# A change to a kernel

A Trainium2 kernel in Tile. Each change is traced through the code before it is run; then its result is given, and at the end why.

## The inputs

From the reference program:

~~~python
D_MODEL = 1024
BATCH = 1
SEQ = 2048
DEPTH = 1
HEAD_DIM = 64
A_HEADS = 6
A_WIDTH = A_HEADS * HEAD_DIM
DILATED_PATTERNS = ((128, 1), (512, 4), (2048, 16))
B_HEADS = 6
B_NOPE = 64
B_ROPE = 32
B_VDIM = 64
Q_RANK = 192
KV_RANK = 128
B_WIDTH = B_HEADS * B_VDIM
ROPE_THETA = 10000.0
QBLOCK = 128
C_GROUPS = 4
C_GROUP_DIM = 64
C_WIDTH = C_GROUPS * C_GROUP_DIM
CHUNK = 128
MIX_WIDTH = A_WIDTH + B_WIDTH + C_WIDTH
D_FF = 4 * D_MODEL
ALPHA = (2 * DEPTH) ** 0.25
BETA = (8 * DEPTH) ** -0.25
EPS = 1e-5
NEG_INF = -1e30
OFF_CQ = 3 * A_WIDTH
OFF_CKV = OFF_CQ + Q_RANK
OFF_KPE = OFF_CKV + KV_RANK
OFF_U = OFF_KPE + B_ROPE
OFF_V = OFF_U + C_WIDTH
P_IN = OFF_V + C_WIDTH
kernel_name = 'hybrid_dilated_mla_sgu_deepnorm_encoder'
_first_inputs = setup_inputs
_narrow_inputs = setup_inputs
~~~

The reference program's inputs, by name, type and shape:

~~~text
x: float32 [1, 2048, 1024]
w_in: float32 [1, 1024, 2016]
q_norm: float32 [1, 192]
w_q_up: float32 [1, 192, 576]
kv_norm: float32 [1, 128]
w_kv_up: float32 [1, 128, 768]
sgu_ln_g: float32 [1, 256]
sgu_ln_b: float32 [1, 256]
sgu_w: float32 [1, 4, 128, 128]
sgu_b: float32 [1, 4, 128]
mix_norm: float32 [1, 1024]
w_out: float32 [1, 1024, 1024]
ln1_g: float32 [1, 1024]
ln1_b: float32 [1, 1024]
w_ff1: float32 [1, 1024, 4096]
b_ff1: float32 [1, 4096]
w_ff2: float32 [1, 4096, 1024]
b_ff2: float32 [1, 1024]
ln2_g: float32 [1, 1024]
ln2_b: float32 [1, 1024]
~~~

## The kernel

This version passes the check below. Parts that the changes do not touch are left out, as marked.

~~~python
import math
from contextlib import ExitStack
import numpy as np
import concourse.bass as bass
import concourse.tile as tile
from concourse import mybir
from concourse._compat import with_exitstack
from concourse.masks import make_identity
F32 = mybir.dt.float32
F32R = mybir.dt.float32r
AF = mybir.ActivationFunctionType
ALU = mybir.AluOpType
AX = mybir.AxisListType
PSUM = bass.MemoryType.PSUM
DRAM = bass.MemoryType.DRAM
S = 2048
DM = 1024
DFF = 4096
P = 128
NH = 6
HD = 64
EPS = 1e-5
ALPHA = 2.0 ** 0.25
TB = 512
NB = S // TB
NT = S // P
KD = DM // P
SLOPES = [float(np.float32(2.0 ** (-8.0 * (i + 1) / NH))) for i in range(NH)]
DILS = (1, 4, 16)
BIG = 1e30
def f(ap):
    return ap.bitcast(F32)
@with_exitstack
def hybrid_layer(ctx: ExitStack, tc: tile.TileContext, a):
    nc = tc.nc
    act, dve, pool, pe, sp = nc.scalar, nc.vector, nc.gpsimd, nc.tensor, nc.sync
    cpool = ctx.enter_context(tc.tile_pool(name="const", bufs=1))
    dpool = ctx.enter_context(tc.tile_pool(name="scratch", bufs=1, space=DRAM))
    ident = cpool.tile([P, P], F32, name="ident")
    make_identity(nc, ident)
    ones = cpool.tile([P, 2], F32, name="ones")
# ... lines 42 to 62 stand in the diff
        pe.matmul(ps, wh, xl, start=False, stop=last)
    def rstd(sp_pool, out, var, n, scale, tag):
        t = sp_pool.tile([P, 16], F32, tag=tag, name=tag)
        dve.tensor_scalar(t[:, :n], var, scale, EPS, ALU.mult, ALU.add)
        pool.tensor_tensor(out, t[:, :n], mhalf[:, :n], op=ALU.pow)
    def bcast(ap, n=P):
        return ap.to_broadcast([n, ap.shape[-1]])
    def projection():
        with ExitStack() as es:
            wp = es.enter_context(tc.tile_pool(name="p1w", bufs=2))
            xp = es.enter_context(tc.tile_pool(name="p1x", bufs=2))
            up = es.enter_context(tc.tile_pool(name="p1u", bufs=1))
            op = es.enter_context(tc.tile_pool(name="p1o", bufs=2))
            pp = es.enter_context(tc.tile_pool(name="p1p", bufs=6, space=PSUM))
            p2 = es.enter_context(tc.tile_pool(name="p1q", bufs=1, space=PSUM))
            wsh = up.tile([P, 4, P], F32R, name="wsh")
            wsl = up.tile([P, 4, P], F32R, name="wsl")
            lng = up.tile([P, 256], F32, name="lng")
            lnb = up.tile([P, 256], F32, name="lnb")
            bs = up.tile([P, 4], F32, name="bs")
            gains = up.tile([P, 3], F32, name="gains")
# ... lines 84 to 88 left out
                wsr = wp.tile([P, 4, P], F32, tag="wmr", name="wsr")
# ... lines 90 to 92 left out
            def load_x(b):
                xh = xp.tile([P, KD, TB], F32R, tag="xh", name=f"xh{b}")
                xl = xp.tile([P, KD, TB], F32R, tag="xl", name=f"xl{b}")
                for q in range(4):
                    xr = xp.tile([P, 2, TB], F32, tag="xr", name=f"xr{b}_{q}")
                    dma(xr, a["xT"][:, 2 * q:2 * q + 2, b * TB:(b + 1) * TB])
                    act.copy(xh[:, 2 * q:2 * q + 2], xr)
                    dve.tensor_tensor(xl[:, 2 * q:2 * q + 2], xr, f(xh[:, 2 * q:2 * q + 2]), op=ALU.subtract)
                return xh, xl
            def load_wf(nm, src, w=1024, two=False):
                wr = wp.tile([P, 1024], F32, tag="wfr", name=f"wfr{nm}")
                if two:
                    dma(wr[0:64, :w], src)
                    dma(wr[64:128, :w], src)
                else:
                    dma(wr[:, :w], src)
                wh = wp.tile([P, 1024], F32R, tag="wfh", name=f"wfh{nm}", bufs=3)
                wl = wp.tile([P, 1024], F32R, tag="wfl", name=f"wfl{nm}", bufs=3)
                act.copy(wh[:, :w], wr[:, :w])
                pool.tensor_tensor(wl[:, :w], wr[:, :w], f(wh[:, :w]), op=ALU.subtract)
                return wh, wl
            def load_wm(nm, w):
                wh = wp.tile([P, KD, 512], F32R, tag="wmh", name=f"wmh_{nm}", bufs=1)
                wl = wp.tile([P, KD, 512], F32R, tag="wml", name=f"wml_{nm}", bufs=1)
                for k in range(KD):
                    wr = wp.tile([P, 512], F32, tag="wmr", name=f"wmr_{nm}{k}")
                    dma(wr[:, :w], a[nm][:, k])
# ... lines 120 to 132 stand in the diff
                def feature(i, b, xb, w):
                    tb = slice(b * TB, (b + 1) * TB)
                    ps = pp.tile([P, TB], F32, tag="mm", name=f"psf{i}_{b}")
                    for k in range(KD):
# ... lines 137 to 150 stand in the diff
                        ws.append(load_wf("0", a["wf"][0]))
                    xs.append(load_x(b))
                    if b == 2 * hf:
                        for i in (1, 2):
                            ws.append(load_wf(f"{i}", a["wf"][i]))
                    sq = [feature(i, b, xs[-1], ws[i]) for i in range(3)]
                    for t in range(4):
                        col = (b % 2) * 4 + t
                        tk = slice(t * P, (t + 1) * P)
                        pe.matmul(ssq[:, 0, col:col + 1], sq[0][:, tk], ones[:, 0:1], start=True, stop=False)
                        pe.matmul(ssq[:, 0, col:col + 1], sq[1][0:64, tk], ones[0:64, 0:1], start=False, stop=True)
                        pe.matmul(ssq[:, 1, col:col + 1], sq[2][:, tk], ones[:, 0:1], start=True, stop=True)
                rr = op.tile([P, 2, 8], F32, tag="rr", name=f"rr{hf}")
                for g, n in ((0, 192), (1, 128)):
                    rstd(op, rr[:, g], ssq[:, g], 8, 1.0 / n, f"rst{g}")
                    dma(r_d[hf][g:g + 1, :].rearrange("o (n p) -> (o p) n", p=P), rr[:, g])
# ... lines 167 to 169 left out
                U = up.tile([P, 8, 256], F32, tag="U", name=f"U{hf}")
                V = up.tile([P, 8, 256], F32, tag="V", name=f"V{hf}")
                mv = op.tile([P, 8, 2], F32, tag="mv", name=f"mv{hf}")
                for i in range(8):
                    xb, tk = xs[i // 4], slice((i % 4) * P, (i % 4 + 1) * P)
                    ps = pp.tile([P, TB], F32, tag="mm", name=f"psuv{hf}_{i}")
# ... lines 176 to 182 left out
                def gate_norm():
# ... lines 184 to 187 left out
                    for j in range(8):
                        dve.tensor_scalar(V[:, j], V[:, j], mv[:, j, 0:1], rv[:, j:j + 1], ALU.subtract, ALU.mult)
                        dve.tensor_tensor(V[:, j], V[:, j], lng, op=ALU.mult)
                        pool.tensor_tensor(V[:, j], V[:, j], lnb, op=ALU.add)
                    for j in range(0, 8, 2):
                        act.copy(vh[:, j:j + 2], V[:, j:j + 2])
                        pool.tensor_tensor(vl[:, j:j + 2], V[:, j:j + 2], f(vh[:, j:j + 2]), op=ALU.subtract)
                    return vh, vl
                def gate_mix(vh, vl):
                    for g in range(4):
                        gs = slice(g * 64, (g + 1) * 64)
                        ps = pp.tile([P, TB], F32, tag="mm", name=f"psc{hf}_{g}")
                        pv = ps.rearrange("p (n c) -> p n c", c=64)
                        mm3(pv, wsh[:, g], wsl[:, g], vh[:, :, gs], vl[:, :, gs], True, True)
                        dve.scalar_tensor_tensor(U[:, :, gs], pv, bs[:, g:g + 1], U[:, :, gs], ALU.add, ALU.mult)
                    sc = op.tile([P, 8], F32, tag="sc", name=f"sc{hf}")
                    for j in range(8):
                        jk = op.tile([P, TB], F32, tag="rb", name=f"jk{hf}_{j}")
                        dve.tensor_tensor_reduce(jk[:, :256], U[:, j], U[:, j], 1.0, 0.0, ALU.mult, ALU.add, sc[:, j:j + 1])
                    rc = op.tile([P, 8], F32, tag="rc", name=f"rc{hf}")
                    rstd(op, rc, sc, 8, 1.0 / 256, "rst1")
                    for j in range(8):
                        dve.tensor_scalar(U[:, j], U[:, j], rc[:, j:j + 1], None, ALU.mult)
                def gate_out():
                    for ft in range(2):
                        for q in range(2):
# ... lines 214 to 306 stand in the diff
                        feature(i, 2 * hf + b, xs[b], w)
                    if i == 3:
                        cn = norm_latents()
# ... lines 310 to 316 stand in the diff
                        gate_out()
                wh, wl = load_wm("wva", 384)
                for i in range(8):
                    xb, tk = xs[i // 4], slice((i % 4) * P, (i % 4 + 1) * P)
# ... lines 321 to 331 stand in the diff
        kp = es.enter_context(tc.tile_pool(name="mk", bufs=1))
        qp = es.enter_context(tc.tile_pool(name="mq", bufs=3))
        ep = es.enter_context(tc.tile_pool(name="me", bufs=3))
        fp = es.enter_context(tc.tile_pool(name="mf", bufs=1))
        dp = es.enter_context(tc.tile_pool(name="md", bufs=3, space=DRAM))
        p_av = es.enter_context(tc.tile_pool(name="mav", bufs=1, space=PSUM))
# ... lines 338 to 362 stand in the diff
        def max_to(s, lim):
            kh = K[s["h"] % 2][0]
            while s["c"] < lim:
                c = s["c"]
                qt, kc = c // 4, c % 4
                ps = p_mx.tile([P, TB], F32, tag="mx", name=f"mx{s['h']}_{s['b']}_{c}")
                pe.matmul(ps, s["QH"][0:96, qt * P:(qt + 1) * P], kh[0:96, kc * TB:(kc + 1) * TB], start=True, stop=True)
                dve.tensor_reduce(s["m16"][:, qt, kc:kc + 1], ps, AX.X, ALU.max)
                s["c"] = c + 1
                if c == 15:
                    m4 = qp.tile([P, 4], F32R, tag="m4", name=f"m4{s['h']}_{s['b']}")
                    dve.tensor_reduce(m4, s["m16"], AX.X, ALU.max, negate=True)
                    mr = dp.tile([1, TB], F32, tag="mr", name=f"mr{s['h']}_{s['b']}")
                    dma(mr.rearrange("o (n p) -> (o p) n", p=P), f(m4))
                    dma(f(s["QH"][96:97, :]), mr)
        def score(s, kt):
            h, b = s["h"], s["b"]
            kk = slice(kt * P, (kt + 1) * P)
            kh, kl = K[h % 2]
            nm = f"{h}_{b}_{kt}"
            if kt == 0:
                s["ac"] = p_ac.tile([P, TB], F32, tag="ac", name=f"ac{nm}")
            st = p_st.tile([P, TB], F32, tag="st", name=f"st{nm}")
            pe.matmul(st, kl[0:96, kk], s["QH"][0:96], start=True, stop=False)
            pe.matmul(st, kh[0:96, kk], s["QL"][0:96], start=False, stop=False)
            pe.matmul(st, kh[0:97, kk], s["QH"][0:97], start=False, stop=True)
            pr = ep.tile([P, TB], F32, tag="pr", name=f"pr{nm}")
# ... lines 390 to 408 left out
        def finish(s):
# ... lines 410 to 412 left out
            act.copy(acs, s["ac"])
            a1 = fp.tile([64, TB], F32, tag="a1", name=f"a1{nm}")
            act.copy(a1, s["av"][64:128])
            y = fp.tile([64, TB], F32, tag="y", name=f"y{nm}", bufs=2)
            dve.tensor_tensor(y, s["av"][0:64], a1, op=ALU.add)
            rc = fp.tile([P, 4], F32, tag="rc", name=f"rc{nm}")
            rb = fp.tile([64, TB], F32, tag="rbc", name=f"rbc{nm}", bufs=2)
            def den():
# ... lines 421 to 426 left out
                dma(rb, bcast(rd, 64))
            def store():
                pool.tensor_tensor(y, y, rb, op=ALU.mult)
                r0 = (h % 2) * 64
                dma(y_d[3 + h // 2][r0:r0 + 64, b * TB:(b + 1) * TB], y)
            due.append([2, den])
            due.append([6, store])
        def tick():
            for e in due:
                e[0] -= 1
# ... lines 437 to 447 stand in the diff
            cur = ahead.pop(i)
            nxt = None
            for kt in range(NT):
                queue.append(score(cur, kt))
                if i == 0:
# ... lines 453 to 464 stand in the diff
                yield
        for e in queue:
            value(*e)
            tick()
        while due:
            tick()
    def dilated(es, p_st, p_mx):
        qp = es.enter_context(tc.tile_pool(name="aq", bufs=2))
        ep = es.enter_context(tc.tile_pool(name="ae", bufs=3))
        fp = es.enter_context(tc.tile_pool(name="af", bufs=1))
        dp = es.enter_context(tc.tile_pool(name="ad", bufs=2, space=DRAM))
# ... lines 476 to 481 stand in the diff
            s = dict(h=h)
# ... lines 483 to 509 stand in the diff
        def tok(ap, d, r, i0, n):
            if d == 1:
                return ap[:, i0:i0 + n]
            return ap[:, r + i0 * d:r + (i0 + n - 1) * d + 1:d]
        def tiles(p):
            d = DILS[p]
            L = S // d
            out = []
            for r in range(d):
                for n in range(L // P):
                    w0, w1 = max(0, n * P - 64), min(L, n * P + 192)
                    out.append((r, n, w0, w1 - w0, w0 - (n * P - 64)))
            return out
        units = []
        for p in range(3):
            ts_ = tiles(p)
            g = 4 if p == 2 else 2
            for u in range(0, len(ts_), g):
                units.append((p, ts_[u:u + g], u))
        NU = len(units)
        def max_to(s, lim):
            while s["u"] < lim:
                u = s["u"]
                p, tl, base = units[u]
                d = DILS[p]
                ps = p_mx.tile([P, TB], F32, tag="mx", name=f"amx{s['h']}_{u}")
                pitch = TB // len(tl)
                for j, (r, n, w0, w, o) in enumerate(tl):
                    pe.matmul(ps[:, j * pitch:j * pitch + w], tok(s["QA"][0:64], d, r, n * P, P),
                              tok(s["KA"][0:64], d, r, w0, w), start=True, stop=True)
                for j, (r, n, w0, w, o) in enumerate(tl):
                    col = {0: n, 1: n * 4 + r, 2: r}[p]
                    jk = ep.tile([P, 256], F32, tag="jk", name=f"jk{s['h']}_{u}_{j}", bufs=1)
                    dve.tensor_tensor_reduce(jk[:, :w], ps[:, j * pitch:j * pitch + w], s["bias"][p][:, o:o + w],
                                             1.0, -3e38, ALU.add, ALU.max, s["mc"][:, p, col:col + 1])
                s["u"] = u + 1
                if s["u"] == NU:
                    max_done(s)
        def max_done(s):
# ... lines 549 to 555 left out
            mm = qp.tile([P, 16], F32R, tag="mm", name=f"mm{h}")
# ... lines 557 to 568 left out
        def av_parts(p, tl):
            out = []
            for j, (r, n, w0, w, o) in enumerate(tl):
                if p == 0:
                    a0 = w0
                    while a0 < w0 + w:
                        bk = (a0 + 64) // TB
                        a1 = min(w0 + w, (bk + 1) * TB - 64)
                        out.append((bk, a0 - (bk * TB - 64), j, a0 - w0, a1 - a0))
                        a0 = a1
                elif p == 1:
                    out.append((r, w0, j, 0, w))
                else:
                    out.append((r // 4, (r % 4) * P, j, 0, w))
            return out
        sched = []
        for u, (p, tl, base) in enumerate(units):
            for part in av_parts(p, tl):
                sched.append((u, p) + part)
        first, last = {}, {}
        for i, e in enumerate(sched):
            first.setdefault((e[1], e[2]), i)
            last[(e[1], e[2])] = i
        def score(s, u):
            p, tl, base = units[u]
            d = DILS[p]
            h = s["h"]
            pitch = TB // len(tl)
            nm = f"{h}_{u}"
            st = p_st.tile([P, TB], F32, tag="st", name=f"ast{nm}")
            for j, (r, n, w0, w, o) in enumerate(tl):
                cs_ = slice(j * pitch, j * pitch + w)
# ... lines 601 to 607 stand in the diff
                rng = [(0, TB)]
                dve.tensor_tensor(tt.rearrange("p (j w) -> p j w", w=P), st.rearrange("p (j w) -> p j w", w=P),
                                  b[:, None, 64:192].to_broadcast([P, 4, P]), op=ALU.add)
            elif ws == [256, 256]:
                rng = [(0, TB)]
                dve.tensor_tensor(tt.rearrange("p (j w) -> p j w", w=256), st.rearrange("p (j w) -> p j w", w=256),
                                  b[:, None, :].to_broadcast([P, 2, 256]), op=ALU.add)
            else:
                rng = []
                for j, (r, n, w0, w, o) in enumerate(tl):
                    rng.append((j * pitch, j * pitch + w))
                    dve.tensor_tensor(tt[:, j * pitch:j * pitch + w], st[:, j * pitch:j * pitch + w], b[:, o:o + w], op=ALU.add)
                if ws[0] == 256:
                    rng = [(0, pitch + ws[1])]
            for x0, x1 in rng:
                act.activation(pr[:, x0:x1], tt[:, x0:x1], AF.Exp, scale=0.125)
            return pr
        def value(s, u, pr):
            h = s["h"]
            for i, (uu, p, bk, c0, j, x0, w) in enumerate(sched):
                if uu != u:
                    continue
                key = (p, bk)
# ... lines 631 to 637 stand in the diff
                    if p == 0:
                        t0 = max(0, bk * TB - 64)
                        t1 = min(S, bk * TB + 448)
                        act.copy(acc[:, t0:t1], src[0:65, t0 - (bk * TB - 64):t1 - (bk * TB - 64)])
                    elif p == 1:
                        dst = tok(acc, 4, bk, 0, 512)
                        dve.tensor_tensor(dst, src[0:65], dst, op=ALU.add)
                    else:
                        dst = acc.rearrange("p (i r) -> p r i", r=16)[:, 4 * bk:4 * bk + 4, :]
                        dve.tensor_tensor(dst, src[0:65].rearrange("p (r i) -> p r i", r=4), dst, op=ALU.add)
        def finish(s):
            h, acc = s["h"], s["acc"]
            dd = dp.tile([1, S], F32, tag="dd", name=f"dd{h}")
            dma(dd, acc[64:65, :])
            dc = fp.tile([P, 16], F32, tag="dc", name=f"dc{h}")
            dma(dc, dd.rearrange("o (p r) -> (o p) r", p=P))
            rc = fp.tile([P, 16], F32, tag="rc", name=f"arc{h}")
            rd = dp.tile([1, S], F32, tag="rd", name=f"ard{h}")
# ... lines 656 to 658 left out
            def store(q):
                rb = fp.tile([64, TB], F32, tag="rb", name=f"arb{h}_{q}", bufs=2)
                qs = slice(q * TB, (q + 1) * TB)
                dma(rb, bcast(rd[:, qs], 64))
                pool.tensor_tensor(acc[0:64, qs], acc[0:64, qs], rb, op=ALU.mult)
                r0 = (h % 2) * 64
                dma(y_d[h // 2][r0:r0 + 64, qs], acc[0:64, qs])
            due.append([2, inv])
# ... lines 667 to 673 stand in the diff
        while due:
            tick()
        yield
# ... lines 677 to 696 stand in the diff
            tick()
    def attention():
        with ExitStack() as es:
            p_st = es.enter_context(tc.tile_pool(name="ast", bufs=3, space=PSUM))
            p_mx = es.enter_context(tc.tile_pool(name="amx", bufs=2, space=PSUM))
# ... lines 702 to 721 left out
        act.activation(t, t, AF.Identity, bias=nb, scale=r)
        pool.tensor_tensor(t, t, g, op=ALU.mult)
        eng_b.tensor_tensor(t, t, b, op=ALU.add)
    def out_projection():
        with ExitStack() as es:
            wp = es.enter_context(tc.tile_pool(name="ow", bufs=1))
            yp = es.enter_context(tc.tile_pool(name="oy", bufs=2))
            tp = es.enter_context(tc.tile_pool(name="ot", bufs=2))
            pp = es.enter_context(tc.tile_pool(name="op", bufs=2, space=PSUM))
            p1 = es.enter_context(tc.tile_pool(name="op1", bufs=1, space=PSUM))
# ... lines 732 to 742 left out
            def load_y(b):
# ... lines 744 to 746 left out
                for g, ks in enumerate(((0, 1, 2), (3, 4, 5), (6, 7))):
                    sq = []
# ... lines 749 to 756 left out
                            q = yp.tile([P, TB], F32, tag="sq", name=f"osq{b}_{k}", bufs=3)
# ... lines 758 to 767 left out
            for b in range(NB):
# ... lines 769 to 772 left out
                for t in range(4):
                    row = b * TB + t * P
                    tk = slice(t * P, (t + 1) * P)
                    xt = tp.tile([P, DM], F32, tag="xt", name=f"xt{b}_{t}")
                    dma(xt, a["x"][row:row + P, :])
                    for n in range(2):
                        cs_ = slice(n * 512, (n + 1) * 512)
# ... lines 780 to 790 left out
    def feed_forward():
        NCH = DFF // 256
        with ExitStack() as es:
            cp = es.enter_context(tc.tile_pool(name="fc", bufs=1))
            wp = es.enter_context(tc.tile_pool(name="fw", bufs=2))
            hp = es.enter_context(tc.tile_pool(name="fh", bufs=4))
            tp = es.enter_context(tc.tile_pool(name="ft", bufs=2))
            p1 = es.enter_context(tc.tile_pool(name="fp1", bufs=4, space=PSUM))
# ... lines 799 to 806 left out
            for hf in range(2):
# ... lines 808 to 810 left out
                for b in range(2):
                    for k in range(KD):
                        pt = p1.tile([P, TB], F32, tag="p1", name=f"pt{hf}_{b}_{k}")
                        for j in range(4):
                            pe.transpose(pt[:, j * P:(j + 1) * P], acc[:, 4 * b + j, k * P:(k + 1) * P], ident)
                        cs_ = slice(b * TB, (b + 1) * TB)
# ... lines 817 to 824 left out
                for c in range(NCH):
                    hid, w2 = [], []
                    for j in range(2):
                        ft = 2 * c + j
# ... lines 829 to 843 left out
                        hl = hp.tile([P, 1024], F32R, tag="hl", name=f"hl{nm}")
                        for b in range(2):
                            cs_ = slice(b * TB, (b + 1) * TB)
# ... lines 847 to 849 left out
                            rl = tp.tile([P, TB], F32, tag="rl", name=f"rl{nm}_{b}")
# ... lines 851 to 869 left out
        for t, src in s(locals()):
# ... lines 871 to 880 left out
        for t, dst in s(locals()):
# ... lines 882 to 892 left out
    kt = lambda m: c(m.reshape(KD, P, -1).transpose(1, 0, 2))
# ... lines 894 to 897 left out
    wkv = n["w_kv_up"][0].reshape(128, NH, 2, HD)
# ... lines 899 to 904 left out
    co, si = np.cos(ang).astype(np.float32).T, np.sin(ang).astype(np.float32).T
# ... lines 906 to 910 left out
        wq0=c(wq[:128]), wq1=c(wq[128:]), wkv=c(np.concatenate([wkv[:, :, 0].reshape(128, 384), wkv[:, :, 1].reshape(128, 384)], axis=1)),
# ... lines 912 to 914 left out
        w1=c(n["w_ff1"][0].reshape(KD, P, DFF // P, P).transpose(2, 1, 0, 3)), b_ff1T=c(n["b_ff1"][0].reshape(DFF // P, P).T),
# ... lines 916 to 931 left out
~~~

## The check

Each version is built for the chip and then run in the instruction-level simulator with its race detector on. The run must end, and the outputs must be finite and agree with the reference within bounds. A version can fail by a data race, a semaphore race, a deadlock, NaN or inf, wrong values, a read of memory that it has not written, or a refusal by the build. The simulator fills memory that was never written with NaN and refuses most reads of bytes that still belong to an earlier tile. Tile gives a tile its slot at its first write; tiles of one tag take their slots in the order in which the code first writes them, while other ready work may be reordered; a deadlock over slots is found when the kernel is built.

## Change 1, to the kernel above

~~~diff
--- before.py
+++ after.py
@@ -42,21 +42,22 @@
     pool.memset(ones, 1.0)
     mhalf = cpool.tile([P, 16], F32, name="mhalf")
     pool.memset(mhalf, -0.5)
-    dt_ = lambda shape, nm, dt=F32R: dpool.tile(shape, dt, name=nm)
-    c_d = [dt_([P, S], f"c_d{i}", F32) for i in range(3)]
-    r_d = [dt_([2, S // 2], f"r_d{i}", F32) for i in range(2)]
-    qa_d = [[dt_([P, S], f"qa_d{i}{x}") for x in "hl"] for i in range(3)]
-    ka_d = [[dt_([P, S], f"ka_d{i}{x}") for x in "hl"] for i in range(3)]
-    va_d = dt_([S, NH, 66], "va_d", F32)
-    qn_d = [[dt_([P, S], f"qn_d{i}{x}") for x in "hl"] for i in range(3)]
-    qp_d = [[dt_([P, S], f"qp_d{i}{x}") for x in "hl"] for i in range(2)]
-    kn_d = [[dt_([P, S], f"kn_d{i}{x}") for x in "hl"] for i in range(3)]
-    kp_d = [dt_([32, S], f"kp_d{x}") for x in "hl"]
-    vv_d = dt_([NH, P, NT, P], "vv_d")
-    y_d = [dt_([P, S], f"y_d{i}", F32) for i in range(8)]
-    x1_d = [dt_([S // 2, DM], f"x1_d{i}", F32) for i in range(2)]
+    dt_ = lambda shape, nm: dpool.tile(shape, F32, name=nm)
+    r_d = [dt_([2, S // 2], f"r_d{i}") for i in range(2)]
+    qa_d = [dt_([P, S], f"qa_d{i}") for i in range(3)]
+    ka_d = [dt_([P, S], f"ka_d{i}") for i in range(3)]
+    va_d = dt_([S, NH, 66], "va_d")
+    qn_d = [dt_([P, S], f"qn_d{i}") for i in range(3)]
+    kn_d = [dt_([P, S], f"kn_d{i}") for i in range(3)]
+    qp_d = [dt_([P, S], f"qp_d{i}") for i in range(2)]
+    kp_d = dt_([32, S], "kp_d")
+    vb_d = dt_([3, P, NT, P], "vb_d")
+    y_d = [dt_([P, S], f"y_d{i}") for i in range(8)]
+    x1_d = [dt_([S // 2, DM], f"x1_d{i}") for i in range(2)]
     def dma(out, in_):
         sp.dma_start(f(out) if out.dtype == F32R else out, f(in_) if in_.dtype == F32R else in_)
+    def put(out, in_):
+        act.dma_start(f(out) if out.dtype == F32R else out, f(in_) if in_.dtype == F32R else in_)
     def mm3(ps, wh, wl, xh, xl, first, last):
         pe.matmul(ps, wh, xh, start=first, stop=False)
         pe.matmul(ps, wl, xh, start=False, stop=False)
@@ -120,13 +121,10 @@
                     act.copy(wh[:, k, :w], wr[:, :w])
                     pool.tensor_tensor(wl[:, k, :w], wr[:, :w], f(wh[:, k, :w]), op=ALU.subtract)
                 return wh, wl
-            def spill(src, dst, nm, rows=P):
-                sh = op.tile([P, TB], F32R, tag="sh", name=f"sh{nm}", bufs=3)
-                sl = op.tile([P, TB], F32R, tag="sl", name=f"sl{nm}", bufs=3)
-                act.copy(sh[:rows], src)
-                dve.tensor_tensor(sl[:rows], src, f(sh[:rows]), op=ALU.subtract)
-                dma(dst[0], sh[:rows])
-                dma(dst[1], sl[:rows])
+            def spill(src, dst, nm):
+                st = op.tile([P, TB], F32, tag="st", name=f"sp{nm}", bufs=4)
+                act.copy(st, src)
+                put(dst, st)
             for hf in range(2):
                 xs = []
                 ssq = p2.tile([P, 2, 8], F32, tag="ssq", name=f"ssq{hf}")
@@ -137,14 +135,14 @@
                         kc = slice(k * P, (k + 1) * P)
                         mm3(ps, w[0][:, kc], w[1][:, kc], xb[0][:, k], xb[1][:, k], k == 0, k == KD - 1)
                     if i < 3:
-                        st = op.tile([P, TB], F32, tag="st", name=f"st{i}_{b}")
+                        st = craw[:, i, (b % 2) * TB:(b % 2 + 1) * TB]
                         act.copy(st, ps)
-                        dma(c_d[i][:, tb], st)
-                        sq = op.tile([P, TB], F32, tag="sh", name=f"sq{i}_{b}", bufs=3)
+                        sq = op.tile([P, TB], F32, tag="st", name=f"sq{i}_{b}", bufs=4)
                         dve.tensor_tensor(sq, st, st, op=ALU.mult)
                         return sq
                     d = qa_d[i - 3] if i < 6 else ka_d[i - 6]
-                    spill(ps, (d[0][:, tb], d[1][:, tb]), f"f{i}_{b}")
+                    spill(ps, d[:, tb], f"f{i}_{b}")
+                craw = up.tile([P, 3, 1024], F32, tag="craw", name=f"craw{hf}")
                 ws = []
                 for b in (2 * hf, 2 * hf + 1):
                     if b == 2 * hf:
@@ -214,93 +212,84 @@
                             pt = pp.tile([P, TB], F32, tag="mm", name=f"pst{hf}_{ft}{q}")
                             for j in range(4):
                                 pe.transpose(pt[:, j * P:(j + 1) * P], U[:, 4 * q + j, ft * P:(ft + 1) * P], ident)
-                            st = op.tile([P, TB], F32, tag="st", name=f"sty{hf}_{ft}{q}")
-                            act.copy(st, pt)
-                            dma(y_d[6 + ft][:, (2 * hf + q) * TB:(2 * hf + q + 1) * TB], st)
+                            spill(pt, y_d[6 + ft][:, (2 * hf + q) * TB:(2 * hf + q + 1) * TB], f"y{hf}_{ft}{q}")
                 def norm_latents():
                     cn = [wp.tile([P, 4, 1024], F32R, tag=t, name=f"cn{t}{hf}", bufs=1) for t in ("wmh", "wml")]
-                    for i in range(3):
-                        for b in range(2):
-                            tb = slice((2 * hf + b) * TB, (2 * hf + b + 1) * TB)
-                            lb = slice(b * TB, (b + 1) * TB)
-                            cr = op.tile([P, TB], F32, tag="st", name=f"cr{i}_{hf}{b}")
-                            rb = op.tile([P, TB], F32, tag="rb", name=f"rb{i}_{hf}{b}")
-                            if i == 1:
-                                dma(cr[0:64], c_d[i][0:64, tb])
-                                dma(cr[64:128], c_d[i][0:64, tb])
-                            else:
-                                dma(cr, c_d[i][:, tb])
-                            g = 1 if i == 2 else 0
+                    for b in range(2):
+                        lb = slice(b * TB, (b + 1) * TB)
+                        for g, tiles in ((0, (0, 1)), (1, (2,))):
+                            rb = op.tile([P, TB], F32, tag="rb", name=f"rb{hf}{b}{g}")
                             dma(rb, bcast(r_d[hf][g:g + 1, lb]))
-                            dve.scalar_tensor_tensor(cr, cr, gains[:, i:i + 1], rb, ALU.mult, ALU.mult)
-                            h = cn[0][:, i, lb]
-                            act.copy(h, cr)
-                            if i == 1:
-                                pool.tensor_tensor(h[64:128], cr[64:128], f(h[64:128]), op=ALU.subtract)
-                            else:
-                                pool.tensor_tensor(cn[1][:, i, lb], cr, f(h), op=ALU.subtract)
+                            for i in tiles:
+                                h = cn[0][:, i, lb]
+                                if i == 1:
+                                    cr = op.tile([P, TB], F32, tag="c1", name=f"c1{hf}{b}", bufs=1)
+                                    dve.tensor_copy(cr[64:128], craw[0:64, 1, lb])
+                                    dve.tensor_copy(cr[0:64], craw[0:64, 1, lb])
+                                else:
+                                    cr = craw[:, i, lb]
+                                dve.scalar_tensor_tensor(cr, cr, gains[:, i:i + 1], rb, ALU.mult, ALU.mult)
+                                act.copy(h, cr)
+                                if i == 1:
+                                    pool.tensor_tensor(h[64:128], cr[64:128], f(h[64:128]), op=ALU.subtract)
+                                else:
+                                    pool.tensor_tensor(cn[1][:, i, lb], cr, f(h), op=ALU.subtract)
                     return cn
+                def tables(b):
+                    tb = slice((2 * hf + b) * TB, (2 * hf + b + 1) * TB)
+                    cs = [wp.tile([P, TB], F32, tag="wmr", name=f"tb{x}{hf}{b}") for x in "cs"]
+                    for x in range(2):
+                        dma(cs[x], a["cs"][x][:, tb])
+                    return cs
                 def rotate(pe_, sw, rows, b, dst, nm, cs):
-                    co, si = cs
-                    t1 = op.tile([P, TB], F32, tag="st", name=f"rt1{nm}")
-                    t2 = op.tile([P, TB], F32, tag="rb", name=f"rt2{nm}")
+                    t1 = op.tile([P, TB], F32, tag="st", name=f"rt1{nm}", bufs=4)
+                    t2 = op.tile([P, TB], F32, tag="st", name=f"rt2{nm}", bufs=4)
+                    tb = slice((2 * hf + b) * TB, (2 * hf + b + 1) * TB)
+                    dve.tensor_tensor(t1[:rows], pe_, cs[0][:rows], op=ALU.mult)
+                    dve.tensor_tensor(t2[:rows], sw, cs[1][:rows], op=ALU.mult)
+                    dve.tensor_tensor(t1[:rows], t1[:rows], t2[:rows], op=ALU.add)
+                    dma(dst[0:rows, tb], t1[:rows])
+                def up_weights():
+                    return (load_wf(f"q0_{hf}", a["wq0"], 768), load_wf(f"q1_{hf}", a["wq1"], 768, two=True),
+                            load_wf(f"kv_{hf}", a["wkv"], 768))
+                def up_project(cn, ws, b):
+                    w0, w1, w2 = ws
                     tb = slice((2 * hf + b) * TB, (2 * hf + b + 1) * TB)
                     lb = slice(b * TB, (b + 1) * TB)
-                    dve.tensor_tensor(t1[:rows], pe_, co[:rows], op=ALU.mult)
-                    dve.tensor_tensor(t2[:rows], sw, si[:rows], op=ALU.mult)
-                    pool.tensor_tensor(t1[:rows], t1[:rows], t2[:rows], op=ALU.add)
-                    sh = op.tile([P, TB], F32R, tag="sh", name=f"rh{nm}", bufs=3)
-                    sl = op.tile([P, TB], F32R, tag="sl", name=f"rl{nm}", bufs=3)
-                    act.copy(sh[:rows], t1[:rows])
-                    pool.tensor_tensor(sl[:rows], t1[:rows], f(sh[:rows]), op=ALU.subtract)
-                    dma(dst[0][0:rows, tb], sh[:rows])
-                    dma(dst[1][0:rows, tb], sl[:rows])
-                def up_project(cn):
-                    w0 = load_wf(f"q0_{hf}", a["wq0"], 768)
-                    w1 = load_wf(f"q1_{hf}", a["wq1"], 768, two=True)
-                    w2 = load_wf(f"kv_{hf}", a["wkv"], 768)
-                    for b in range(2):
-                        tb = slice((2 * hf + b) * TB, (2 * hf + b + 1) * TB)
-                        cs = [op.tile([P, TB], F32, tag=f"tb{x}", name=f"tb{x}{hf}{b}", bufs=1) for x in "cs"]
-                        for x in range(2):
-                            dma(cs[x], a["cs"][x][:, tb])
-                        lb = slice(b * TB, (b + 1) * TB)
-                        kr = op.tile([P, TB], F32, tag="rb", name=f"kr{hf}{b}")
-                        sw = op.tile([P, TB], F32, tag="st", name=f"ks{hf}{b}")
-                        dma(kr[0:32], c_d[1][64:96, tb])
-                        dma(sw[0:32], c_d[1][96:128, tb])
-                        rotate(kr[0:32], sw[0:32], 32, b, kp_d, f"k{hf}{b}", cs)
-                        prev = None
-                        for i in range(6):
-                            ps = pp.tile([P, TB], F32, tag="mm", name=f"psq{hf}{b}_{i}")
-                            hc = slice(i * P, (i + 1) * P)
-                            mm3(ps, w0[0][:, hc], w0[1][:, hc], cn[0][:, 0, lb], cn[1][:, 0, lb], True, False)
-                            pe.matmul(ps, w1[0][:, hc], cn[0][:, 1, lb], start=False, stop=False)
-                            pe.matmul(ps, w1[1][0:64, hc], cn[0][0:64, 1, lb], start=False, stop=True)
-                            if i < 3:
-                                spill(ps, (qn_d[i][0][:, tb], qn_d[i][1][:, tb]), f"q{hf}{b}_{i}")
-                            elif i == 3:
-                                prev = ps
-                            elif i == 4:
-                                rotate(prev, ps, P, b, qp_d[0], f"qa{hf}{b}", cs)
-                            else:
-                                rotate(ps[0:64], ps[64:128], 64, b, qp_d[1], f"qb{hf}{b}", cs)
-                        for i in range(3):
-                            ps = pp.tile([P, TB], F32, tag="mm", name=f"psk{hf}{b}_{i}")
-                            hc = slice(i * P, (i + 1) * P)
-                            mm3(ps, w2[0][:, hc], w2[1][:, hc], cn[0][:, 2, lb], cn[1][:, 2, lb], True, True)
-                            spill(ps, (kn_d[i][0][:, tb], kn_d[i][1][:, tb]), f"k{hf}{b}_{i}")
-                        for t in range(4):
-                            tk = slice(b * TB + t * P, b * TB + (t + 1) * P)
-                            ps = pp.tile([P, TB], F32, tag="mm", name=f"psv{hf}{b}_{t}")
-                            mm3(ps[:, :384], cn[0][:, 2, tk], cn[1][:, 2, tk], w2[0][:, 384:768], w2[1][:, 384:768], True, True)
-                            pv = ps[:, :384].rearrange("p (h c) -> p h c", c=HD)
-                            vt = wp.tile([P, NH, P], F32R, tag="wfr", name=f"vt{hf}{b}_{t}")
-                            act.copy(vt[:, :, 0:HD], pv)
-                            dve.tensor_tensor(vt[:, :, HD:P], pv, f(vt[:, :, 0:HD]), op=ALU.subtract)
-                            i = (2 * hf + b) * 4 + t
-                            dma(vv_d[:, :, i].rearrange("h p c -> p h c"), vt)
-                cn = None
+                    cs = tables(b)
+                    prev = None
+                    for i in range(6):
+                        ps = pp.tile([P, TB], F32, tag="mm", name=f"psq{hf}{b}_{i}")
+                        hc = slice(i * P, (i + 1) * P)
+                        mm3(ps, w0[0][:, hc], w0[1][:, hc], cn[0][:, 0, lb], cn[1][:, 0, lb], True, False)
+                        pe.matmul(ps, w1[0][:, hc], cn[0][:, 1, lb], start=False, stop=False)
+                        pe.matmul(ps, w1[1][0:64, hc], cn[0][0:64, 1, lb], start=False, stop=True)
+                        if i < 3:
+                            spill(ps, qn_d[i][:, tb], f"q{hf}{b}_{i}")
+                        elif i == 3:
+                            prev = ps
+                        elif i == 4:
+                            rotate(prev, ps, P, b, qp_d[0], f"qa{hf}{b}", cs)
+                        else:
+                            rotate(ps[0:64], ps[64:128], 64, b, qp_d[1], f"qb{hf}{b}", cs)
+                    kr = op.tile([P, TB], F32, tag="st", name=f"kr{hf}{b}", bufs=4)
+                    dve.tensor_copy(kr[0:32], craw[64:96, 1, lb])
+                    ks = op.tile([P, TB], F32, tag="st", name=f"ks{hf}{b}", bufs=4)
+                    dve.tensor_copy(ks[0:32], craw[96:128, 1, lb])
+                    rotate(kr[0:32], ks[0:32], 32, b, kp_d, f"k{hf}{b}", cs)
+                    for i in range(3):
+                        ps = pp.tile([P, TB], F32, tag="mm", name=f"psk{hf}{b}_{i}")
+                        hc = slice(i * P, (i + 1) * P)
+                        mm3(ps, w2[0][:, hc], w2[1][:, hc], cn[0][:, 2, lb], cn[1][:, 2, lb], True, True)
+                        spill(ps, kn_d[i][:, tb], f"k{hf}{b}_{i}")
+                    for t in range(4):
+                        tk = slice(b * TB + t * P, b * TB + (t + 1) * P)
+                        ps = pp.tile([P, TB], F32, tag="mm", name=f"psv{hf}{b}_{t}")
+                        mm3(ps[:, :384], cn[0][:, 2, tk], cn[1][:, 2, tk], w2[0][:, 384:768], w2[1][:, 384:768], True, True)
+                        st = op.tile([P, TB], F32, tag="st", name=f"spv{hf}{b}_{t}", bufs=4)
+                        act.copy(st[:, :384], ps[:, :384])
+                        i = (2 * hf + b) * 4 + t
+                        put(vb_d[:, :, i].rearrange("h p c -> p h c"), st[:, :384].rearrange("p (h c) -> p h c", c=P))
                 for i in range(3, 9):
                     w = load_wf(f"{hf}_{i}", a["wf"][i])
                     for b in range(2):
@@ -310,7 +299,9 @@
                     elif i == 4:
                         vhl = gate_norm()
                     elif i == 5:
-                        up_project(cn)
+                        uw = up_weights()
+                        up_project(cn, uw, 0)
+                        up_project(cn, uw, 1)
                     elif i == 6:
                         gate_mix(*vhl)
                     elif i == 7:
@@ -321,11 +312,11 @@
                     ps = pp.tile([P, TB], F32, tag="mm", name=f"psva{hf}_{i}")
                     for k in range(KD):
                         mm3(ps[:, :384], xb[0][:, k, tk], xb[1][:, k, tk], wh[:, k, :384], wl[:, k, :384], k == 0, k == KD - 1)
-                    va = op.tile([P, NH, 66], F32, tag="st", name=f"stva{hf}_{i}")
+                    va = op.tile([P, NH, 66], F32, tag="st", name=f"stva{hf}_{i}", bufs=4)
                     pool.memset(va[:, :, 64:66], 1.0)
-                    dve.tensor_copy(va[:, :, 0:64], ps[:, :384].rearrange("p (h c) -> p h c", c=HD))
+                    act.copy(va[:, :, 0:64], ps[:, :384].rearrange("p (h c) -> p h c", c=HD))
                     t0 = hf * 1024 + i * P
-                    dma(va_d[t0:t0 + P], va)
+                    put(va_d[t0:t0 + P], va)
     def latent(es, p_st, p_mx):
         SC = 96.0 ** -0.5
         LAG = 2
@@ -338,25 +329,43 @@
         p_ac = es.enter_context(tc.tile_pool(name="mac", bufs=1, space=PSUM))
         K = [[kp.tile([97, S], F32R, name=f"K{x}{i}") for x in "HL"] for i in range(2)]
         VV = {}
-        def load_k(h, rope=False):
-            for x in range(2):
-                t = K[h % 2][x]
-                dma(t[0:64], kn_d[h // 2][x][(h % 2) * 64:(h % 2) * 64 + 64, :])
-                if rope:
-                    dma(t[64:96], kp_d[x])
-            if rope:
-                pool.memset(f(K[h % 2][0][96:97]), 1.0)
-        def load_v(h):
-            VV[h] = kp.tile([P, NT, P], F32R, tag="VV", name=f"VV{h}", bufs=2)
-            dma(VV[h], vv_d[h])
+        vraw = {}
+        def split_k(t, rows, raw, c):
+            act.copy(t[0][rows, c], raw[rows])
+            dve.tensor_tensor(t[1][rows, c], raw[rows], f(t[0][rows, c]), op=ALU.subtract)
+        def load_k(h, b):
+            tb = slice(b * TB, (b + 1) * TB)
+            raw = qp.tile([96, TB], F32, tag="raw", name=f"kr{h}_{b}", bufs=2)
+            dma(raw[0:64], kn_d[h // 2][(h % 2) * 64:(h % 2) * 64 + 64, tb])
+            rows = slice(0, 64)
+            if h < 2:
+                dma(raw[64:96], kp_d[:, tb])
+                rows = slice(0, 96)
+                if b == 0:
+                    pool.memset(f(K[h][0][96:97]), 1.0)
+            return lambda: split_k(K[h % 2], rows, raw, tb)
+        def load_v(h, c):
+            if c == 0:
+                VV[h] = kp.tile([P, NT, P], F32R, tag="VV", name=f"VV{h}", bufs=2)
+            raw = kp.tile([P, 8, 64], F32, tag="vraw", name=f"vraw{h}_{c}")
+            t = slice(8 * c, 8 * c + 8)
+            dma(raw, vb_d[h // 2][:, t, (h % 2) * 64:(h % 2) * 64 + 64])
+            def split():
+                act.copy(VV[h][:, t, 0:64], raw)
+                dve.tensor_tensor(VV[h][:, t, 64:128], raw, f(VV[h][:, t, 0:64]), op=ALU.subtract)
+            return split
         def load_q(h, b):
             tb = slice(b * TB, (b + 1) * TB)
             s = dict(h=h, b=b)
-            for x in range(2):
-                t = qp.tile([97, TB], F32R, tag=f"Q{x}", name=f"Q{x}{h}_{b}")
-                dma(t[0:64], qn_d[h // 2][x][(h % 2) * 64:(h % 2) * 64 + 64, tb])
-                dma(t[64:96], qp_d[h // 4][x][(h % 4) * 32:(h % 4) * 32 + 32, tb])
-                s["Q" + "HL"[x]] = t
+            raw = qp.tile([96, TB], F32, tag="raw", name=f"qr{h}_{b}", bufs=2)
+            dma(raw[0:64], qn_d[h // 2][(h % 2) * 64:(h % 2) * 64 + 64, tb])
+            dma(raw[64:96], qp_d[h // 4][(h % 4) * 32:(h % 4) * 32 + 32, tb])
+            for x in "HL":
+                s["Q" + x] = qp.tile([97, TB], F32R, tag=f"Q{x}", name=f"Q{x}{h}_{b}")
+            def split():
+                act.copy(s["QH"][0:96], raw)
+                dve.tensor_tensor(s["QL"][0:96], raw, f(s["QH"][0:96]), op=ALU.subtract)
+            s["split"] = split
             s["m16"] = qp.tile([P, 4, 4], F32, tag="m16", name=f"m16{h}_{b}")
             s["c"] = 0
             return s
@@ -437,11 +446,19 @@
             while due and due[0][0] <= 0:
                 due.pop(0)[1]()
         steps = [(h, b) for h in range(NH) for b in range(NB)]
-        load_k(0, True)
-        ahead = {0: load_q(*steps[0]), 1: load_q(*steps[1])}
-        load_v(0)
-        load_k(1, True)
+        ahead = {}
+        for i in range(2):
+            ahead[i] = load_q(*steps[i])
+            if i == 0:
+                ks = [load_k(0, 0), load_k(0, 1)]
+            ahead[i]["split"]()
+        for b in range(NB):
+            if b >= 2:
+                ks.append(load_k(0, b))
+            ks[b]()
         max_to(ahead[0], 16)
+        for c in range(2):
+            load_v(0, c)()
         yield
         queue = []
         for i, (h, b) in enumerate(steps):
@@ -453,12 +470,19 @@
                     max_to(ahead[1], min(16, (kt + 1) * 2))
                 if kt == 0 and i + 2 < len(steps):
                     nxt = ahead[i + 2] = load_q(*steps[i + 2])
-                if kt == 4 and b == 0 and 1 <= h + 1 < NH:
-                    if h > 0:
-                        load_k(h + 1)
-                    load_v(h + 1)
-                if nxt is not None and kt >= 2:
-                    max_to(nxt, min(16, ((kt - 1) * 16 + 12) // 13))
+                if kt == 2 and nxt is not None:
+                    nxt["split"]()
+                if b < 2 and h + 1 < NH:
+                    if kt in (4, 8):
+                        kfn = load_k(h + 1, 2 * b + (kt == 8))
+                    if kt in (7, 11):
+                        kfn()
+                    if kt == 12:
+                        vfn = load_v(h + 1, b)
+                    if kt == 15:
+                        vfn()
+                if nxt is not None and kt >= 3:
+                    max_to(nxt, min(16, ((kt - 2) * 16 + 12) // 13))
                 if len(queue) > LAG:
                     value(*queue.pop(0))
                 tick()
@@ -476,6 +500,8 @@
         p_av = es.enter_context(tc.tile_pool(name="aav", bufs=1, space=PSUM))
         D = fp.tile([P, 256], F32, name="D")
         dma(D, a["dist"])
+        KB = fp.tile([65, S], F32R, name="KB")
+        pool.memset(f(KB[64:65]), 1.0)
         def prep(h):
             hp, o = h // 2, (h % 2) * 64
             rows = slice(o, o + 64)
@@ -483,27 +509,44 @@
             QA = qp.tile([P, S], F32R, tag="QA", name=f"QA{h}")
             QB = qp.tile([65, S], F32R, tag="QB", name=f"QB{h}")
             KA = qp.tile([P, S], F32R, tag="KA", name=f"KA{h}")
-            KB = qp.tile([65, S], F32R, tag="KB", name=f"KB{h}", bufs=1)
-            dma(QA[0:64], qa_d[hp][0][rows])
-            dma(KA[0:64], ka_d[hp][0][rows])
-            dma(QA[64:128], qa_d[hp][0][rows])
-            dma(KA[64:128], ka_d[hp][1][rows])
-            dma(QB[0:64], qa_d[hp][1][rows])
-            dma(KB[0:64], ka_d[hp][0][rows])
-            pool.memset(f(KB[64:65]), 1.0)
             s.update(QA=QA, QB=QB, KA=KA, KB=KB, V=[], bias=[])
-            for p, d in enumerate(DILS):
-                bt = qp.tile([P, 256], F32, tag=f"bias{p}", name=f"bias{h}_{p}")
-                pool.tensor_scalar(bt, D, -8.0 * SLOPES[h] * d, None, ALU.mult)
-                s["bias"].append(bt)
-                v = qp.tile([P, d, NT // d, 66], F32, tag=f"v{p}", name=f"v{h}_{p}")
+            def load(c, fns):
+                cs_ = slice(c * TB, (c + 1) * TB)
+                qr = qp.tile([P, TB], F32, tag="qr", name=f"aqr{h}_{c}")
+                kr = qp.tile([P, TB], F32, tag="kr", name=f"akr{h}_{c}")
+                for j in range(2):
+                    dma(qr[64 * j:64 * j + 64], qa_d[hp][rows, cs_])
+                    dma(kr[64 * j:64 * j + 64], ka_d[hp][rows, cs_])
+                def split():
+                    act.copy(QA[:, cs_], qr)
+                    act.copy(KA[:, cs_], kr)
+                    dve.tensor_tensor(QB[0:64, cs_], qr[0:64], f(QA[0:64, cs_]), op=ALU.subtract)
+                    dve.tensor_tensor(KA[64:128, cs_], kr[64:128], f(KA[64:128, cs_]), op=ALU.subtract)
+                return split
+            fns = {}
+            s["parts"] = []
+            for c in range(4):
+                s["parts"].append(lambda c=c: fns.__setitem__(c, load(c, fns)))
+                if c >= 1:
+                    s["parts"].append(lambda c=c: fns[c - 1]())
+            s["parts"].append(lambda: fns[3]())
+            def rest():
+                for p, d in enumerate(DILS):
+                    bt = qp.tile([P, 256], F32, tag=f"bias{p}", name=f"bias{h}_{p}")
+                    pool.tensor_scalar(bt, D, -8.0 * SLOPES[h] * d, None, ALU.mult)
+                    s["bias"].append(bt)
+            s["parts"].insert(0, rest)
+            def values(p):
+                d = DILS[p]
+                v = qp.tile([P, d, NT // d, 66], F32, tag=f"v{p}", name=f"v{h}_{p}", bufs=1)
                 src = va_d[:, h].rearrange("(n p r) c -> p r n c", r=d, p=P)
                 for r in range(d if d == 4 else 1):
                     if d == 16:
                         dma(v[:, :, 0], src[:, :, 0])
                     else:
                         dma(v[:, r], src[:, r])
-                s["V"].append(v.rearrange("p r n c -> p (r n) c"))
+                s["V"].append(v.rearrange("p r n c -> p (r n) c")[:, :, 0:65])
+            s["values"] = values
             s["mc"] = qp.tile([P, 3, 16], F32, tag="mc", name=f"mc{h}")
             s["u"] = 0
             return s
@@ -601,7 +644,7 @@
                 pe.matmul(st[:, cs_], tok(s["KA"], d, r, n * P, P), tok(s["QA"], d, r, w0, w), start=True, stop=False)
                 pe.matmul(st[:, cs_], tok(s["KB"], d, r, n * P, P), tok(s["QB"], d, r, w0, w), start=False, stop=True)
             tt = ep.tile([P, TB], F32, tag="tt", name=f"tt{nm}", bufs=2)
-            pr = ep.tile([P, TB], F32, tag="pr", name=f"apr{nm}")
+            pr = ep.tile([P, TB], F32, tag="pr", name=f"apr{nm}", bufs=2)
             b = s["bias"][p]
             ws = [e[3] for e in tl]
             if p == 2:
@@ -631,7 +674,7 @@
                 pitch = TB // len(units[u][1])
                 if first[key] == i:
                     s[key] = p_av.tile([66, TB], F32, tag="av", name=f"aav{h}_{p}_{bk}")
-                pe.matmul(s[key][0:65, c0:c0 + w], s["V"][p][:, units[u][2] + j, 0:65], pr[:, j * pitch + x0:j * pitch + x0 + w],
+                pe.matmul(s[key][0:65, c0:c0 + w], s["V"][p][:, units[u][2] + j], pr[:, j * pitch + x0:j * pitch + x0 + w],
                           start=(first[key] == i), stop=(last[key] == i), skip_group_check=True)
                 if last[key] == i:
                     src, acc = s[key], s["acc"]
@@ -667,7 +710,9 @@
             for q in range(4):
                 due.append([4 + q, lambda q=q: store(q)])
         cur = prep(0)
-        yield
+        for e in cur["parts"]:
+            e()
+            yield
         for u in range(0, NU, 2):
             max_to(cur, u + 2)
             yield
@@ -677,20 +722,32 @@
         yield
         for h in range(NH):
             nxt = None
+            for c in range(2):
+                dma(KB[0:64, c * 1024:(c + 1) * 1024], cur["KA"][0:64, c * 1024:(c + 1) * 1024])
             cur["acc"] = fp.tile([65, S], F32, tag="acc", name=f"acc{h}", bufs=1)
             pend = []
             for u in range(NU):
+                p = units[u][0]
+                if len(cur["V"]) <= p:
+                    cur["values"](p)
                 if u == 1 and h + 1 < NH:
                     nxt = prep(h + 1)
                 pend.append((u, score(cur, u)))
-                if nxt is not None and u >= 2:
-                    max_to(nxt, min(NU, (u - 1) * 3 // 2 + 1))
+                if nxt is not None:
+                    if nxt["parts"]:
+                        nxt["parts"].pop(0)()
+                        if nxt["parts"]:
+                            nxt["parts"].pop(0)()
+                    else:
+                        max_to(nxt, min(NU, (u - 5) * 2))
                 if len(pend) > 1:
                     e = pend.pop(0)
                     value(cur, *e)
                 tick()
                 yield
             value(cur, *pend[0])
+            if nxt is not None:
+                max_to(nxt, NU)
             finish(cur)
             cur = nxt
         while due:
~~~

### Trace

1. The hunks, in order.
   - DRAM scratch becomes F32 single copies. `c_d` and `vv_d` go, `vb_d` comes, and `put` issues DMAs from ACT.
   - `spill` copies once into tag `st`, bufs 4. Tags `sh` and `sl` go.
   - `feature` writes raw latents into `craw` [P,3,1024], and `sq` uses `st`.
   - `norm_latents`, `tables` (tag `wmr`), `rotate` and `up_project` are rewritten. The V output goes to `vb_d`, and `va` is copied by ACT.
   - Latent: `load_k`, `load_v` and `load_q` load raw F32 and split on chip (tags `raw` bufs 2, `vraw` bufs 1), with a new prologue and new kt slots.
   - Dilated: `KB` is one tile filled from `KA`. `prep` returns `parts`, `values(p)` uses bufs 1, `pr` has bufs 2, and the head loop is rescheduled.

2. DRAM shapes. `put(vb_d[:, :, i].rearrange("h p c -> p h c"), ...)` views 384 columns as 3 x 128. Head h sits at column h*64 = (h//2)*128 + (h%2)*64. `load_v` reads `vb_d[h//2][:, t, (h%2)*64:...]`, so h=5 takes columns 320 to 383. `kp_d` gets 32 rows, `qp_d[1]` gets 64 rows, and heads 4 and 5 read its rows 0:64. The names and indices agree.

3. `craw`. Does every reader find its bytes? `feature(i, b)` writes `craw[:, i, (b % 2)*TB:...]` for i=0..2 and both b, before `norm_latents` at i==3. Tiles 0 and 2 are scaled in place, once per `lb`. Tile 1 is copied to `c1` in both halves (`cr[64:128]`, `cr[0:64]`) and the scaling hits `c1` only, so `craw[64:96,1]` and `craw[96:128,1]` are still raw when `kr` and `ks` copy them. The groups match: g=0 covers 0 and 1, g=1 covers 2. `cn[1][:,1]` stays unwritten, and no matmul reads it, since `w1` uses only `cn[0][:,1]`.

4. Slots of `st`, 4 in all. In the latent phase sq0, sq1 and sq2 are live together until the ssq matmuls: three. For the key rotation kr, ks, t1 and t2 make four; t1 needs kr and cs, t2 needs ks, and each has its own slot. Earlier owners wait only on their DMA or their rotation. No cycle.

5. Slots of `wmr`, 2 in all. `tables(0)` takes both and `tables(1)` waits for the key rotation of b=0, which precedes it in the code. The next `load_wm` comes later. `wfh`/`wfl`, 3 slots: q0, q1 and kv are held through both `up_project` calls, and the i=5 weight was last read by features emitted earlier. The next load is i=6. Closed.

6. SBUF space in projection, in bytes.
   - p1w: 8192+12288+12288+16384+16384+4096 = 69632.
   - p1x: 32768+32768+8192 = 73728.
   - p1u: 6144 (wsh, wsl, lng, lnb), 64 for the small ones, 16384 (U, V), 12288 (craw), giving 34880.
   - p1o: 8192+4096+2048 plus about 640, near 14976.
   - Const: about 608.

   That is 193824. The lines placing vh and vl are left out; at 8192 each in a single buffer the total is 210208, against about 208 KiB, some 212,800. Growth over the old form is 12288+4096+2048-12288-4096 = 2048. The visible sum fits with about 2.5 KiB left, so this is a small residual risk.

7. Attention space. Added: raw 4096, vraw 2048, qr and kr 8192. Removed: three `v` tags with one buffer fewer each, 3*4224 = 12672, and one `pr` of 2048. `KB` only moves. The net is -384.

8. Latent prologue. Does `raw` with 2 slots deadlock? First writes run q0, k0, k1, q1, k2, k3. k1 waits for the release of q0, whose readers are `ahead[0]["split"]`, needing only q0 and fresh QH/QL. q1 waits for k0, read by `ks[0]()`, which stands after the q1 split in the code. That split of k0 depends on k0's DMA and K alone, not on q1, and other ready work may be reordered, so the build can place it first. k1's reader is likewise free. k2 comes after `ks[1]()`. No instruction needs its own successor.

9. Latent steady state. At b=0, kt 4 loads chunk 0 (split at 7) and kt 8 loads chunk 1 (split at 11). At b=1 chunks 2 and 3 follow. `nxt` for (h+1,0) is first taken at b=2, so K is complete. The overwritten K[(h+1)%2] belonged to h-1, whose scores were all emitted. For h>=2 rows are 0:64, and rows 64:96 keep the head-independent rope from heads 0 and 1; row 96 is memset for both. `load_v(h+1, b)` covers t 0..7 and 8..15. `vraw` is written at kt 12 and read at 15. The two VV slots serve h and h+1, and the lagged values of h-1 end by kt 2.

10. Max schedule. kt=3 gives 28//13 = 2, kt=15 gives 220//13 = 16. `QH` is split at kt 2, before the first max. Row 96 is written at c==15, a full step before its first score.

11. Dilated `parts`. Late binding? Both lambdas carry `c=c`. The order is rest, load0, load1, split0, load2, split1, load3, split2, split3: nine entries, at most two qr/kr live. QA gets the high part in both halves; KA holds high in 0:64 and low in 64:128, the subtraction reading `kr[64:128]` against `KA[64:128]`, same quadrant. QB gets the low part. This reproduces the old three products.

12. Head loop. NU = 8+8+4 = 20. From u=1 two parts go per trip, the ninth at u=5. At u=6 the limit is 2, at u=15 it is 20. `max_done` then gets ticks at u=15 to 19, five in all, where the old form reached 20 at u=14. Its own delays are in lines left out; nothing printed shows more than five needed for it.

13. `KB`. Each head DMAs `KA[0:64]` into it after all scores of the previous head; Tile tracks both the read of KA and the earlier reads of KB. Row 64 keeps its 1.0, since the DMA touches 0:64 only. Completion is waited on through the semaphore, which the Trainium skill's DMA page requires for a write that is later read.

14. `values(p)` is emitted at u=0, 8 and 16, before the first value of that p. The slot of the previous head is free because `value(cur, *pend[0])` precedes. `pr` with 2 slots holds u-1 and u. The slice moved to `[:, :, 0:65]` gives the same operand.

15. Engine legality. No GpSimd operand lies in PSUM: `spill`, `va` and `st` copies are on ACT, and the rotation reads PSUM on DVE with one PSUM input each, in keeping with the PSUM page of the Trainium skill. Shifted copies such as 64:96 to 0:32 start on quadrants and have one input.

16. Weighing. The riskiest new access is the two-slot `raw` prologue, closed by `ks[b]()` depending only on its own DMA. After it come the projection space and the unseen `max_done` delay. No printed line leads to a fault, so the forecast is that the run completes with correct values.

Verdict before the run: it passes the check (chance of passing: 85 in 100).

### Result

The version passed the check.

## Why change 1 passed

A near version deadlocked:

~~~text
DeadlockException: Deadlock detected!
Tile KB1_4958 (needed by I-4969, InstMemset from kernel.py::534) is waiting for a slot of tag 'KB' of pool 'aq' (bufs=1); all of that tag's slots are held by KB0_3452.
Tile bias2_2_6617 (needed by I-6618, InstTensorScalarPtr from kernel.py::537) is waiting for a slot of tag 'bias2' of pool 'aq' (bufs=2); all of that tag's slots are held by bias0_2_3459, bias1_2_4974.
Tile v1_2_7891 (needed by I-7892, InstDMACopy from kernel.py::58) is waiting for a slot of tag 'v2' of pool 'aq' (bufs=1); all of that tag's slots are held by v0_2_6219.
[cut]
~~~

From that version to this one:

~~~diff
--- before.py
+++ after.py
@@ -501,4 +501,6 @@
         D = fp.tile([P, 256], F32, name="D")
         dma(D, a["dist"])
+        KB = fp.tile([65, S], F32R, name="KB")
+        pool.memset(f(KB[64:65]), 1.0)
         def prep(h):
             hp, o = h // 2, (h % 2) * 64
@@ -508,5 +510,4 @@
             QB = qp.tile([65, S], F32R, tag="QB", name=f"QB{h}")
             KA = qp.tile([P, S], F32R, tag="KA", name=f"KA{h}")
-            KB = qp.tile([65, S], F32R, tag="KB", name=f"KB{h}", bufs=1)
             s.update(QA=QA, QB=QB, KA=KA, KB=KB, V=[], bias=[])
             def load(c, fns):
@@ -520,5 +521,4 @@
                     act.copy(QA[:, cs_], qr)
                     act.copy(KA[:, cs_], kr)
-                    dve.tensor_copy(KB[0:64, cs_], kr[0:64])
                     dve.tensor_tensor(QB[0:64, cs_], qr[0:64], f(QA[0:64, cs_]), op=ALU.subtract)
                     dve.tensor_tensor(KA[64:128, cs_], kr[64:128], f(KA[64:128, cs_]), op=ALU.subtract)
@@ -532,5 +532,4 @@
             s["parts"].append(lambda: fns[3]())
             def rest():
-                pool.memset(f(KB[64:65]), 1.0)
                 for p, d in enumerate(DILS):
                     bt = qp.tile([P, 256], F32, tag=f"bias{p}", name=f"bias{h}_{p}")
@@ -724,4 +723,6 @@
         for h in range(NH):
             nxt = None
+            for c in range(2):
+                dma(KB[0:64, c * 1024:(c + 1) * 1024], cur["KA"][0:64, c * 1024:(c + 1) * 1024])
             cur["acc"] = fp.tile([65, S], F32, tag="acc", name=f"acc{h}", bufs=1)
             pend = []
~~~

The tightest place is `KB`: one buffer, read as `tok(s["KB"], ...)` by every score of a head, while `prep(h + 1)` runs inside that head's unit loop.

In the near version KB was a fresh tile of tag 'KB' with bufs=1 for each head. Its first write, `pool.memset(f(KB[64:65]), 1.0)` in `rest`, was emitted at u == 1 of head 0. The message says that this write of KB1_4958 (I-4969) waits for the slot held by KB0_3452. KB0 is released only after head 0's last score, u = 19. The same `split` also wrote KB1 with `dve.tensor_copy`, ahead of head 1's maxima and interleaved with head 0's remaining scores. The likely cycle is that those scores sit behind work needing KB1; the message is cut and does not name it. The waits for bias2_2_6617 and v1_2_7891 fit head 0's last scores and values never being scheduled.

In this version `KB = fp.tile(...)` is allocated once. Row 64 is set once, and rows 0:64 are refilled from `cur["KA"][0:64]` at the top of each head, after all scores of the previous head. `prep` touches no `KB` bytes. The deciding rule, that a new tile waits for release of its tag's slot, comes from the message.

On a chip. No chip run of this version is shown, and a pass in the simulator leaves that open.

The trace in hindsight. Step 13 decided it: the refill stands after the previous head's scores. It argued data order and did not ask what a per-head slot would do to `prep`, which is the near version's fault. Step 10 is false: "a full step before its first score" fails for the first two steps. `max_to(ahead[0], 16)` ends in the prologue just before step 0, and `ahead[1]` reaches 16 at kt = 7 of step 0, eight trips before it is used; the dependency on row 96 protects both. The result settles the space doubt of step 6 (about 2.5 KiB left, with vh and vl guessed), the `raw` order of step 8, which leaned on reordering, and the unseen `max_done` delay of step 12.

To carry over. When preparation of the next head moves inside the current head's loop, check each bufs=1 tag that it writes first: if the current head still reads that tile in later trips, compare where its last read and the new first write stand in the code.
